# A change to a kernel

A Trainium2 kernel in raw Bass. Each change is traced through the code before it is run; then its result is given, and at the end why.

## The inputs

From the reference program:

~~~python
D_MODEL = 1024
BATCH = 1
SEQ = 128
DEPTH = 2
DEC_BATCH = 1
DEC_SEQ = 512
PAST_LEN = 128
GRID_W = 64
N_MIXERS = 2
N_REC_LAYERS = (DEPTH + 1) // 2
N_ATTN_LAYERS = DEPTH // 2
N_MOD = 6
EPS = 1e-6
NEG_INF = -1e30
REC_HEADS = 8
REC_DK = D_MODEL // REC_HEADS
REC_DV = D_MODEL // REC_HEADS
REC_CHUNK = 64
ATTN_HEADS = 16
ATTN_KV_HEADS = 4
ATTN_GROUPS = ATTN_HEADS // ATTN_KV_HEADS
HEAD_DIM = D_MODEL // ATTN_HEADS
WINDOW = 128
ATTN_SCALE = HEAD_DIM ** -0.5
ROPE_BASE = 10000.0
PEER_HEADS = 8
PEER_NKEYS = 128
PEER_EXPERTS = PEER_NKEYS * PEER_NKEYS
PEER_TOPK = 16
PEER_DQ = 256
PEER_DQ_HALF = PEER_DQ // 2
PEER_TOKEN_BLOCK = 128
kernel_name = 'hgrn2_swa_peer_diffusion_step'
_drawn_inputs = setup_inputs
def setup_inputs(seed: int = 0) -> dict:
    key = jax.random.key(seed)
    ks = jax.random.split(key, 23)
    D = D_MODEL
    nrm = lambda k, shape, s: jax.random.normal(k, shape, jnp.float32) * s
    return {
        'x_prompt': nrm(ks[0], (BATCH, SEQ, D), 1.0),
        'x_sample': nrm(ks[1], (DEC_BATCH, DEC_SEQ, D), 1.0),
        'c': nrm(ks[2], (DEC_BATCH, D), 1.0),
        'state_rec': nrm(ks[3], (DEC_BATCH, N_REC_LAYERS, 2, REC_HEADS, REC_DK, REC_DV), 0.5),
        'cache_k': nrm(ks[4], (DEC_BATCH, N_ATTN_LAYERS, PAST_LEN, ATTN_KV_HEADS, HEAD_DIM), 1.0),
        'cache_v': nrm(ks[5], (DEC_BATCH, N_ATTN_LAYERS, PAST_LEN, ATTN_KV_HEADS, HEAD_DIM), 1.0),
        'c_ctx': nrm(ks[6], (D,), 1.0),
        'norm_w': 1.0 + nrm(ks[7], (DEPTH, 2, D), 0.02),
        'ada_w': nrm(ks[8], (DEPTH, D, N_MOD * D), 0.5 * D ** -0.5),
        'ada_b': nrm(ks[9], (DEPTH, N_MOD * D), 0.02),
        'rec_w_in': nrm(ks[10], (N_REC_LAYERS, D, 5 * D), D ** -0.5),
        'rec_lb': nrm(ks[11], (N_REC_LAYERS, 2, REC_HEADS * REC_DK), 0.5),
        'rec_gn_w': 1.0 + nrm(ks[12], (N_REC_LAYERS, REC_DV), 0.02),
        'rec_w_out': nrm(ks[13], (N_REC_LAYERS, D, D), D ** -0.5),
        'attn_w_qkv': nrm(ks[14], (N_ATTN_LAYERS, D, (ATTN_HEADS + 2 * ATTN_KV_HEADS) * HEAD_DIM), D ** -0.5),
        'attn_qn_w': 1.0 + nrm(ks[15], (N_ATTN_LAYERS, HEAD_DIM), 0.02),
        'attn_kn_w': 1.0 + nrm(ks[16], (N_ATTN_LAYERS, HEAD_DIM), 0.02),
        'attn_sink': nrm(ks[17], (N_ATTN_LAYERS, ATTN_HEADS), 1.0),
        'attn_w_out': nrm(ks[18], (N_ATTN_LAYERS, ATTN_HEADS * HEAD_DIM, D), (ATTN_HEADS * HEAD_DIM) ** -0.5),
        'peer_w_q': nrm(ks[19], (DEPTH, D, PEER_HEADS * PEER_DQ), D ** -0.5),
        'peer_keys': nrm(ks[20], (DEPTH, PEER_HEADS, 2, PEER_NKEYS, PEER_DQ_HALF), PEER_DQ_HALF ** -0.5),
        'peer_u': nrm(ks[21], (DEPTH, PEER_EXPERTS, D), D ** -0.5),
        'peer_v': nrm(ks[22], (DEPTH, PEER_EXPERTS, D), PEER_HEADS ** -0.5),
    }
def setup_inputs(seed=0):
    import zlib
    import numpy as np
    out = dict(_drawn_inputs(seed))
    spreads = {}
    factors = {'state_rec': 8.0,
     'cache_k': 3.689,
     'cache_v': 2.963,
     'rec_gn_w': 8.0,
     'attn_qn_w': 8.0,
     'attn_sink': 64.0}
    for name, (base, spread) in spreads.items():
        noise = np.random.default_rng([zlib.crc32(name.encode()), seed]).standard_normal(out[name].shape)
        drawn = base * np.exp(spread * noise) if base else spread * noise
        out[name] = __import__('jax').numpy.asarray(drawn.astype(out[name].dtype))
    for name, factor in factors.items():
        out[name] = (out[name] * factor).astype(out[name].dtype)
    return out
~~~

## The kernel

This version passes the check below. Parts that the changes do not touch are left out, as marked.

~~~python
from contextlib import ExitStack
import numpy as np
import concourse.bass as bass
from concourse import mybir
P = 128
D = 1024
KD = D // P
CTX, LAT = 128, 512
T = CTX + LAT
NT = T // P
NMOD = 6
RH = 8
AH, AKV, HD = 16, 4, 64
HALFT = T // 2
BANK = 512
C0 = BANK - CTX
EPS = 1e-6
NEG = -1e30
LEVELS = 7
PH, NK, TK = 8, 128, 16
# ... lines 21 to 28 left out
ds = bass.ds
def segments():
    return ((slice(0, CTX), slice(C0, BANK)), (slice(CTX, T), slice(BANK, BANK + LAT)))
class Modulation:
# ... lines 33 to 36 left out
        self.nc, self.cst, self.ada_w, self.adab_in, self.modT = nc, cst, ada_w, adab_in, modT
        self.wst = [sb(f"ada_wst{s}", [P, KD, 512]) for s in range(2)]
# ... lines 39 to 50 left out
    def sp(self, sp, n, s):
        sp.wait_ge(self.rowp, n + 1)
        sp.dma_start(self.wst[s][:], self.ada_w[n]).then_inc(self.w_in[s], 16)
# ... lines 54 to 102 left out
class Norm:
    def __init__(self, nc, ctx, cst, tag, modT, which, sq, hT, sum_ps):
        sem = lambda n: nc.alloc_semaphore(n + tag)
        self.nc, self.cst, self.modT, self.which = nc, cst, modT, which
        self.sq, self.hT, self.sum_ps = sq, hT, sum_ps
        self.rstd = ctx.enter_context(nc.sbuf_tensor("rstd" + tag, [P, T], F32))
        self.gain = ctx.enter_context(nc.sbuf_tensor("gain" + tag, [P, KD, 2], F32))
        self.squares = sem("norm_squares")
# ... lines 111 to 115 left out
    def act(self, act):
        nc = self.nc
        for k in range(KD):
            nc.scalar.activation(self.sq[:, k], self.cst.XT[:, k], ACT.Square).then_inc(self.squares, 1)
# ... lines 120 to 127 left out
    def pe(self, pe):
        nc = self.nc
        for k in range(KD):
            pe.wait_ge(self.squares, k + 1)
# ... lines 132 to 149 left out
def out_projection(nc, cst, w_out, yT, modT, tag):
    with nc.cleanup_on_exit(), ExitStack() as ctx:
        sem = lambda n: nc.alloc_semaphore(n + tag)
        wst = ctx.enter_context(nc.sbuf_tensor("wo_st" + tag, [P, 4, KD, P], F32))
        ps = [ctx.enter_context(nc.psum_tensor(f"wo_ps{s}" + tag, [P, 2 * BANK], F32)) for s in range(2)]
# ... lines 155 to 158 left out
        def _(sp):
            for m in range(KD):
                if m >= 4:
                    sp.wait_ge(prod, m - 3)
                sp.dma_start(wst[:, m % 4], w_out[m]).then_inc(w_in[m % 4], 16)
        @block.tensor
        def _(pe):
            for m in range(KD):
# ... lines 167 to 169 left out
                for k in range(KD):
                    for tok, col in segments():
                        last = nc.tensor.matmul(ps[m % 2][:, col], wst[:, m % 4, k, :], yT[:, k, tok],
# ... lines 173 to 175 left out
        def _(dve):
            for m in range(KD):
                dve.wait_ge(prod, m + 1)
                for c, (tok, col) in enumerate(segments()):
                    last = nc.vector.scalar_tensor_tensor(cst.XT[:, m, tok], ps[m % 2][:, col],
                                                          modT[:, 2 * KD + m, c:c + 1], cst.XT[:, m, tok],
                                                          op0=ALU.mult, op1=ALU.add)
                last.then_inc(psum_free, 1)
def rec_mixer(nc, cst, modT, w_in_d, gn_in, masks_in, st_in, st_out, yT):
    Q_, FF_, FB_, G_, V_ = range(5)
    with nc.cleanup_on_exit(), ExitStack() as ctx:
        sb = lambda n, s, d=F32: ctx.enter_context(nc.sbuf_tensor(n, s, d))
        sem = lambda n: nc.alloc_semaphore(n)
        hT = sb("rec_hT", [P, KD, T])
        ms = sb("rec_ms", [P, RH, T])
        wst = sb("rec_wst", [P, 5, KD, P])
        masks = sb("rec_masks", [P, 2 * LEVELS, P], I32)
# ... lines 193 to 199 left out
        tot = [sb(f"rec_tot{d}", [P, 2 * T]) for d in range(2)]
        acc = sb("rec_acc", [P, T])
        kt = [sb(f"rec_kt{d}", [P, NT, P]) for d in range(2)]
# ... lines 203 to 208 left out
        norm = Norm(nc, ctx, cst, "_rec", modT, 0, yT, hT, psA[0])
        small_in = sem("rec_small_in")
        wsem = [sem(f"rec_w_in{n}") for n in range(5)]
        proj = sem("rec_proj")
        psa_read = sem("rec_psa_read")
        zsem = sem("rec_z")
        zfree = sem("rec_zfree")
# ... lines 216 to 231 left out
        def _(sp):
            sp.dma_start(masks[:], masks_in).then_inc(small_in, 16)
            sp.dma_start(gn[:], gn_in).then_inc(small_in, 16)
            def head(h, first):
                for n in range(5):
                    if not first:
                        sp.wait_ge(proj, 5 * h + n - 4)
                    sp.dma_start(wst[:, n], w_in_d[h, n]).then_inc(wsem[n], 16)
                if not first:
# ... lines 241 to 249 left out
            with sp.Fori(1, RH) as h:
                head(h, False)
                store(h - 1)
            store(RH - 1)
            sp.wait_ge(st_sv, 32 * RH)
# ... lines 255 to 277 stand in the diff
                    a = slice(P * t, P * t + P)
                    last = nc.tensor.matmul(ps[:, C0 + P * t:C0 + P * t + P], lhs[:, a], rhs[:, a],
                                            start=True, stop=True)
# ... lines 281 to 290 stand in the diff
                        tiles(0, h, ksum, zz["q"])
                        continue
                    d, l = divmod(n - 1, LEVELS)
                    i = (n - 1) % 3
# ... lines 295 to 311 stand in the diff
                    for j in range(4):
                        t = (0 if j == 3 else j + 1) if d == 0 else (0 if j == 3 else 4 - j)
# ... lines 314 to 322 stand in the diff
                    a, o = slice(P * t, P * t + P), psB[n % 2][:, C0 + P * t:C0 + P * t + P]
                    last = nc.tensor.matmul(o, zz["v"][:, a], acc[:, a], start=True, stop=(t == 0))
                    if t > 0:
                        nc.tensor.matmul(o, st[:, 0, t - 1, :], qf[0][:, a], start=False, stop=False)
# ... lines 327 to 339 stand in the diff
            head(RH - 2, 0, RH - 1)
            head(RH - 1, 1, None)
        @block.scalar
# ... lines 343 to 352 stand in the diff
                        dst = zz["q" if n == Q_ else "g"]
                        nc.scalar.activation(dst[:], src, ACT.Silu)
                    elif n in (FF_, FB_):
                        nc.scalar.activation(zz[f"f{n - FF_}"][:], src, ACT.Sigmoid)
                        nc.scalar.activation(zz[f"k{n - FF_}"][:], src, ACT.Sigmoid, scale=-1.0)
# ... lines 358 to 375 stand in the diff
        @block.vector
        def _(dve):
            norm.dve(dve)
            dve.sem_inc(zfree, 2)
            dve.sem_inc(psb_read, 2)
            dve.wait_ge(small_in, 32)
            def build(h, s, n):
                zz = z[s]
                d, l = divmod(n - 1, LEVELS)
                i, H = (n - 1) % 3, 1 << l
                nb = T // H
                at = 2 * T - 2 * nb
# ... lines 388 to 390 left out
                if l == 0:
                    nc.vector.tensor_tensor(ql[i][:], zz["q"][:], zz[f"f{d}"][:], ALU.mult)
                else:
                    grow(d, l, q_src, ql[i], zz[f"k{d}"] if l == 1 else k_src, kl[i], zz)
                dve.drain().then_inc(lvl, 1)
            def grow(d, l, q_src, q_dst, k_src, k_dst, zz):
                H = 1 << l
# ... lines 398 to 407 stand in the diff
                    other = pair[:, :, 1 - e].unsqueeze(2).to_broadcast([P, nb, h2])
                    nc.vector.tensor_tensor(dv[:, :, e, :], sv[:, :, e, :], other, ALU.mult)
                    nc.vector.tensor_copy(dv[:, :, 1 - e, :], sv[:, :, 1 - e, :])
            def take(h, n):
                dve.wait_ge(full, NB * h + n + 1)
                dve.sem_inc(seen, 1)
                src = psB[n % 2][:, C0:C0 + T].rearrange("p (t x) -> p t x", x=P)
# ... lines 415 to 417 left out
                else:
                    nc.vector.copy_predicated(dst, masks[:, n - 1, :].unsqueeze(1).to_broadcast([P, NT, P]),
                                              src).then_inc(psb_read, 1)
                dve.drain()
            def head(h, s, last):
                zz = z[s]
                dve.wait_ge(zsem, h + 1)
                nc.vector.tensor_tensor(ksum[:], zz["k0"][:], zz["k1"][:], ALU.add)
                dve.drain().then_inc(lvl, 1)
                for n in range(1, 15):
                    build(h, s, n)
                    take(h, n - 1)
                    if n % LEVELS == 0:
                        d = n // LEVELS - 1
                        i = (n - 1) % 3
                        grow(d, LEVELS, ql[i], qf[d], kl[i], kf[d], zz)
                        dve.drain().then_inc(accr, 1)
                take(h, 14)
                for d in range(2):
                    n = TR0 + d
                    dve.wait_ge(full, NB * h + n + 1)
                    nc.vector.tensor_copy(kt[d][:].rearrange("p t x -> p (t x)"),
                                          psB[n % 2][:, C0:C0 + T]).then_inc(psb_read, 1)
# ... lines 441 to 447 left out
                for j in range(3):
                    for d in range(2):
                        t = j + 1 if d == 0 else 4 - j
                        decay = tot[d][:, 2 * T - 2 * NT + t:2 * T - 2 * NT + t + 1]
                        nc.vector.scalar_tensor_tensor(st[:, d, j + 1, :], st[:, d, j, :], decay,
                                                       psB[UU % 2][:, BANK * d + P * j:BANK * d + P * j + P],
                                                       op0=ALU.mult, op1=ALU.add)
# ... lines 455 to 459 left out
                nc.vector.tensor_copy(oT[:], psB[OO % 2][:, C0:C0 + T])
                nc.vector.tensor_tensor(yT[:, ds(h, 1), :].rearrange("p a t -> p (a t)"),
                                        psB[OO % 2][:, C0:C0 + T], zz["g"][:], ALU.mult)
# ... lines 463 to 465 left out
                dve.sem_inc(zfree, 1)
                dve.wait_ge(full, NB * h + NN + 1)
                nc.vector.tensor_scalar(ms[:, ds(h, 1), :].rearrange("p a t -> p (a t)"),
                                        psB[NN % 2][:, C0:C0 + T], 1.0 / P, EPS, ALU.mult, ALU.add)
# ... lines 470 to 472 left out
            with dve.Fori(1, RH // 2) as i:
# ... lines 474 to 477 left out
            nc.vector.scalar_tensor_tensor(yT[:], yT[:], gn[:, 0:1], ms[:], op0=ALU.mult, op1=ALU.mult)
def peer_scores(nc, cst, modT, wqk, h_hi, h_lo, vals, idxs, tag):
    NS = 2 * PH
    with nc.cleanup_on_exit(), ExitStack() as ctx:
        sb = lambda n, s, d=F32: ctx.enter_context(nc.sbuf_tensor(n + tag, s, d))
        sem = lambda n: nc.alloc_semaphore(n + tag)
        hT, sq = sb("ps_hT", [P, KD, T]), sb("ps_sq", [P, KD, T])
        wst = [sb(f"ps_wst{s}", [P, KD + 1, P]) for s in range(4)]
        qT = [sb(f"ps_qT{s}", [P, T]) for s in range(2)]
        sc = [sb(f"ps_sc{s}", [P, NT, P]) for s in range(2)]
        sc2 = sb("ps_sc2", [P, NT, P])
        v8, i8 = sb("ps_v8", [P, NT, TK]), sb("ps_i8", [P, NT, TK], U32)
# ... lines 490 to 501 left out
        def _(sp):
            for s in range(4):
                sp.dma_start(wst[s][:], wqk[s]).then_inc(w_in[s], 16)
            with sp.Fori(1, NS // 4) as i:
                for s in range(4):
                    sp.wait_ge(spr, 4 * i + s - 3)
                    sp.dma_start(wst[s][:], wqk[4 * i + s]).then_inc(w_in[s], 16)
# ... lines 509 to 540 left out
        def _(act):
# ... lines 542 to 544 left out
            nc.scalar.activation(h_hi[:], hT[:], ACT.Copy).then_inc(split, 1)
# ... lines 546 to 586 left out
class EarlyHidden:
    def __init__(self, nc, ctx, uT, h_hi, h_lo, hid, base, ps_slots, tag):
        sb = lambda n, s, d=F32: ctx.enter_context(nc.sbuf_tensor(n + tag, s, d))
        sem = lambda n: nc.alloc_semaphore(n + tag)
        self.nc, self.uT, self.h_hi, self.h_lo, self.hid, self.base = nc, uT, h_hi, h_lo, hid, base
# ... lines 592 to 598 left out
        self.u_in = [sem(f"eh_u_in{s}") for s in range(2)]
        self.uh = sem("eh_uh")
        self.ul = sem("eh_ul")
        self.hp = sem("eh_hp")
        self.hg = sem("eh_hg")
        self.sv = [sem(f"eh_sv{s}") for s in range(2)]
    def start_act(self, act):
        act.sem_inc(self.hg, self.nps)
        for s in range(2):
            act.sem_inc(self.sv[s], 16)
    def start_pe(self, pe):
        pe.sem_inc(self.hp, 2)
    def start_pool(self, pool):
        pool.sem_inc(self.ul, 2)
    def sp(self, sp, m, s):
        sp.wait_ge(self.ul, m + 1)
        sp.dma_start(self.ust[s][:], self.uT[self.base + m]).then_inc(self.u_in[s], 16)
    def take_high(self, act, m, rnd, s):
        act.wait_ge(self.u_in[s], 16 * rnd + 16)
        act.wait_ge(self.hp, m + 1)
        self.nc.scalar.activation(self.u_hi[s][:], self.ust[s][:], ACT.Copy).then_inc(self.uh, 1)
    def take_low(self, pool, m, s):
        pool.wait_ge(self.uh, m + 1)
        self.nc.gpsimd.tensor_tensor(self.u_lo[s][:], self.ust[s][:], self.u_hi[s][:],
                                     ALU.subtract).then_inc(self.ul, 1)
    def pe(self, pe, m, s):
        pe.wait_ge(self.ul, m + 3)
        pe.wait_ge(self.hg, m + 1)
        hidden_products(self.nc, self.psH[s % self.nps], self.u_hi[s], self.u_lo[s],
                        self.h_hi, self.h_lo).then_inc(self.hp, 1)
    def gelu(self, act, m, rnd, s):
        act.wait_ge(self.hp, m + 3)
        act.wait_ge(self.sv[s], 16 * rnd + 16)
        self.nc.scalar.activation(self.ge[s][:].rearrange("p (a x) -> p a x", a=2),
                                  self.psH[s % self.nps][:, :, 0:HALFT], ACT.Gelu).then_inc(self.hg, 1)
        act.drain()
        act.dma_start(self.hid[self.base + m], self.ge[s][:]).then_inc(self.sv[s], 16)
    def loop_sp(self, sp, tiles):
        with sp.Fori(0, tiles // 2) as i:
            for s in range(2):
                self.sp(sp, 2 * i + s, s)
    def loop_pool(self, pool, tiles):
        self.start_pool(pool)
        with pool.Fori(0, tiles // 2) as i:
# ... lines 643 to 647 left out
def hidden_products(nc, ps, hi, lo, h_hi, h_lo):
    prods = [(a, b, k) for k in range(KD) for a, b in ((hi, h_hi), (hi, h_lo), (lo, h_hi))]
    for m, (a, b, k) in enumerate(prods):
        for x in range(2):
            last = nc.tensor.matmul(ps[:, x, 0:HALFT], a[:, k, :], b[:, k, HALFT * x:HALFT * x + HALFT],
                                    start=(m == 0), stop=(m == len(prods) - 1))
    return last
def peer_select(nc, cst, vals, idxs, picks, early, before, per, tag, ada=None):
    W = PH * TK
    with nc.cleanup_on_exit(), ExitStack() as ctx:
# ... lines 658 to 668 left out
        ps = ctx.enter_context(nc.psum_tensor("sl_ps" + tag, [P, 3, W], F32))
# ... lines 670 to 673 left out
        eh = EarlyHidden(nc, ctx, *early, 2, "_sl" + tag)
        mod = Modulation(nc, ctx, cst, *ada, tag) if ada else None
        tiles = before + per * NT
        block = ctx.enter_context(nc.Block())
        @block.sync
        def _(sp):
# ... lines 680 to 685 left out
            for m in range(2, before):
                eh.sp(sp, m, m % 2)
            with sp.Fori(0, NT) as t:
                for x in range(per):
                    eh.sp(sp, before + per * t + x, x % 2)
# ... lines 691 to 696 left out
        def _(act):
# ... lines 698 to 707 left out
            for m in range(1, before - 1):
                step(m, m // 2, m % 2)
            with act.Fori(0, NT) as t:
                for x in range(per):
                    m0 = before - 1 + x
# ... lines 713 to 719 stand in the diff
                nc.scalar.activation(picks[:, :, ds(P * t, P)], ps[:], ACT.Copy).then_inc(taken, 1)
            for m in (tiles - 2, tiles - 1):
                eh.gelu(act, m, m // 2, m % 2)
            eh.finish(act, tiles)
        @block.tensor
        def _(pe):
# ... lines 726 to 731 left out
            for m in range(before):
                eh.pe(pe, m, m % 2)
            with pe.Fori(0, NT) as t:
                for x in range(per):
                    if mod:
                        mod.pe(pe, t + 1, 2 * t + 2 + x, x)
                    eh.pe(pe, before + per * t + x, x % 2)
                pe.wait_ge(rows, t + 1)
                pe.wait_ge(taken, t + 1)
                for j in range(3):
                    last = nc.tensor.transpose(ps[:, j, :], row[:, j, :], cst.ident[:])
                last.then_inc(trs, 1)
        @block.vector
        def _(dve):
# ... lines 746 to 750 left out
            with dve.Fori(0, NT) as t:
                nc.vector.tensor_copy(vt[:], vals[:, ds(t, 1)].rearrange("p o a k -> p (o a) k"))
                nc.vector.tensor_copy(it[:], idxs[:, ds(t, 1)].rearrange("p o a k -> p (o a) k"))
# ... lines 754 to 783 left out
                for j in range(2):
                    e4 = eq[j][:].rearrange("p (h k) a -> p h k a", k=TK)
                    nc.vector.tensor_tensor(e4, e4, it[:, PH * j:PH * j + PH, :].unsqueeze(2)
                                            .to_broadcast([P, PH, TK, TK]), ALU.mult)
# ... lines 788 to 796 left out
                nc.vector.tensor_tensor(row[:, 2, :].rearrange("p (h k) -> p h k", k=TK),
                                        ex[:].rearrange("p (h k) -> p h k", k=TK),
                                        den[:].unsqueeze(2).to_broadcast([P, PH, TK]), ALU.mult)
# ... lines 800 to 803 left out
def peer_gates(nc, cst, picks, gates, early, tag):
    TB, TU, TI = 32, 16, 8
    NBL, NU = T // TB, T // TU
    with nc.cleanup_on_exit(), ExitStack() as ctx:
# ... lines 808 to 816 left out
        ps = [ctx.enter_context(nc.psum_tensor(f"gt_ps{q}" + tag, [P, TI, NK], F32)) for q in range(3)]
# ... lines 818 to 826 left out
        def _(dve):
# ... lines 828 to 833 left out
            with dve.Fori(0, NU // 2) as i:
                for r in range(2):
# ... lines 836 to 843 left out
                    nc.vector.tensor_tensor(ohl[r][:], oh2[:], part[3], ALU.mult)
                    dve.drain().then_inc(oh, 1)
        @block.tensor
        def _(pe):
            pe.sem_inc(mm, 2)
            eh.start_pe(pe)
            with pe.Fori(0, NBL // 2) as i:
                for r in range(4):
                    pe.wait_ge(oh, 4 * i + r + 1)
                    for g in range(2):
                        c = 2 * r + g
                        pe.wait_ge(ev, 8 * i + LAST[c] + 4)
                        for x in range(TI):
                            o = ps[SLOT[c]][:, x, :]
# ... lines 858 to 867 left out
        def _(act):
            act.sem_inc(ev, 3)
            eh.start_act(act)
            def rows(i, s, first):
                if not first:
                    act.wait_ge(sv[s], 16 * i)
                for q in range(4):
                    if q % 2 == 0:
                        act.wait_ge(mm, 2 * (2 * i + s) + q // 2 + 3)
                    nc.scalar.activation(gs[s][:, :, 8 * q:8 * q + 8].rearrange("p j t -> p t j"),
                                         ps[SLOT[4 * s + q]][:], ACT.Copy).then_inc(ev, 1)
                act.drain()
                act.dma_start(gates[:, ds(2 * i + s, 1)].rearrange("p o j t -> p (o j t)"),
# ... lines 881 to 886 left out
            with act.Fori(1, NBL // 2) as i:
# ... lines 888 to 898 left out
def peer_experts(nc, cst, modT, uT, v, gates, hid, early, h_hi, h_lo, tag):
    J, TB = 4, 32
    NG = NK // J
    with nc.cleanup_on_exit(), ExitStack() as ctx:
# ... lines 903 to 908 left out
        gst = [sb(f"ex_gst{s}", [P, T // TB, J, TB]) for s in range(2)]
        est = [sb(f"ex_est{s}", [P, J, T]) for s in range(2)]
        u_hi = [sb(f"ex_uhi{s}", [P, KD, P], BF16) for s in range(2)]
        u_lo = [sb(f"ex_ulo{s}", [P, KD, P], BF16) for s in range(2)]
        v_hi = [sb(f"ex_vhi{s}", [P, J, KD, P], BF16) for s in range(2)]
        v_lo = [sb(f"ex_vlo{s}", [P, J, KD, P], BF16) for s in range(2)]
        ge = [sb(f"ex_ge{s}", [P, T]) for s in range(2)]
        gh = sb("ex_gh", [P, T])
        g_hi = [sb(f"ex_ghi{s}", [P, J, T], BF16) for s in range(2)]
        g_lo = [sb(f"ex_glo{s}", [P, J, T], BF16) for s in range(2)]
        psH = [pst(f"ex_psH{s}") for s in range(2)]
        psV = [pst(f"ex_psV{s}") for s in range(2)]
        u_in = [sem(f"ex_u_in{s}") for s in range(2)]
        v_in = [sem(f"ex_v_in{s}") for s in range(2)]
        g_in = [sem(f"ex_g_in{s}") for s in range(2)]
        uh, ul = sem("ex_uh"), sem("ex_ul")
        vh, vl = sem("ex_vh"), sem("ex_vl")
        hp, hg = sem("ex_hp"), sem("ex_hg")
# ... lines 927 to 967 stand in the diff
                    pe.wait_ge(hr, J * g + 3 * J)
                    pe.wait_ge(vl, J * g + J + 2)
                pe.wait_ge(vr, KD * g + k + 1)
                prods = [(a, b, q) for q in range(J) for a, b in ((v_hi, g_hi), (v_hi, g_lo), (v_lo, g_hi))]
                for m, (a, b, q) in enumerate(prods):
                    for x in range(2):
                        last = nc.tensor.matmul(psV[k % 2][:, x, 0:HALFT], a[s][:, q, k, :],
                                                b[s][:, q, HALFT * x:HALFT * x + HALFT],
                                                start=(m == 0), stop=(m == len(prods) - 1))
                last.then_inc(vp, 1)
            def group(g, s, is_early):
                for q in range(J):
                    if not is_early:
                        hidden(g, q)
                    output(g - 1, 2 * q, 1 - s)
# ... lines 983 to 1012 stand in the diff
                for q in range(J):
                    if not is_early:
                        if q < J - 1:
                            take_u(g, q + 1)
                        elif not last:
                            take_u(g + 1, 0)
# ... lines 1019 to 1038 stand in the diff
                nc.vector.tensor_tensor(v_lo[s][:, q], vst[q % 2][:], v_hi[s][:, q], ALU.subtract).then_inc(vl, 1)
            def gate(g, q, s, is_early):
                if q == 0:
                    dve.wait_ge(g_in[s], g_in_count(g, s, is_early))
                if is_early:
# ... lines 1044 to 1050 stand in the diff
                dve.wait_ge(vp, KD * g + KD)
                nc.vector.tensor_copy(g_hi[s][:, q], gh[:])
                dve.drain()
                nc.vector.tensor_tensor(g_lo[s][:, q], gh[:], g_hi[s][:, q], ALU.subtract)
                dve.drain().then_inc(hr, 1)
            def add_up(g, k):
# ... lines 1057 to 1059 left out
            def group(g, s, is_early, first=False, last=False):
                for q in range(J):
                    if not is_early:
                        if q < J - 1:
                            take_u(g, q + 1)
                        elif not last:
                            take_u(g + 1, 0)
                    gate(g, q, s, is_early)
                    take_v(g, q, s)
                    if not first:
                        add_up(g - 1, 2 * q)
                        add_up(g - 1, 2 * q + 1)
            dve.sem_inc(ul, 2)
# ... lines 1073 to 1089 stand in the diff
            for k in range(KD):
                for c, tok in ((0, slice(0, CTX)), (1, slice(CTX, T))):
                    nc.vector.scalar_tensor_tensor(cst.XT[:, k, tok], facc[:, k, tok], modT[:, 5 * KD + k, c:c + 1],
                                                   cst.XT[:, k, tok], op0=ALU.mult, op1=ALU.add)
            dve.drain()
# ... lines 1095 to 1100 stand in the diff
        with ExitStack() as c1:
            vals = c1.enter_context(nc.sbuf_tensor("vals" + tag, [P, NT, 2 * PH, TK], F32))
# ... lines 1103 to 1110 stand in the diff
KCOLS = 2 * P + LAT
def attn_project(nc, cst, modT, a, zT, ktp, vp):
    NZ = NQ + NKV
    with nc.cleanup_on_exit(), ExitStack() as ctx:
        sb = lambda n, s, d=F32: ctx.enter_context(nc.sbuf_tensor(n, s, d))
        sem = lambda n: nc.alloc_semaphore(n)
        hT = sb("ap_hT", [P, KD, T])
        wst = [sb(f"ap_wst{s}", [P, KD, P]) for s in range(2)]
# ... lines 1119 to 1129 left out
        norm = Norm(nc, ctx, cst, "_ap", modT, 0, zT[:, 0:KD, :], hT, psA[0])
# ... lines 1131 to 1149 left out
        def _(sp):
            for s in range(2):
                sp.dma_start(wst[s][:], a["wqk_att"][s]).then_inc(w_in[s], 16)
# ... lines 1153 to 1161 left out
            with sp.Fori(1, NZ // 2) as i:
                for s in range(2):
                    sp.wait_ge(pr, 2 * i + s - 1)
                    sp.dma_start(wst[s][:], a["wqk_att"][2 * i + s]).then_inc(w_in[s], 16)
# ... lines 1166 to 1172 left out
        def _(pe):
            norm.pe(pe)
            pe.wait_ge(c_in, 80)
            def project(i, s, first=False):
                n = 2 * i + s
                pe.wait_ge(w_in[s], 16 * i + 16)
                pe.wait_ge(zc, n + 1)
                for k in range(KD):
                    if first:
                        pe.wait_ge(norm.ready, k + 1)
                    for tok, col in segments():
                        last = nc.tensor.matmul(psA[s][:, col], wst[s][:, k, :], hT[:, k, tok],
                                                start=(k == 0), stop=(k == KD - 1))
                last.then_inc(pr, 1)
            def sums(n, s, first=False):
                pe.wait_ge(zc, n + 3)
                if not first:
                    pe.wait_ge(iv, n)
                for tok, col in segments():
                    last = nc.tensor.matmul(psB[:, col], heads[:], sqz[s][:, tok], start=True, stop=True)
# ... lines 1193 to 1445 left out
def program(nc, a, stage):
    with ExitStack() as ctx:
        sb = lambda n, s, d=F32: ctx.enter_context(nc.sbuf_tensor(n, s, d))
        cst = Const()
        cst.XT = sb("XT", [P, KD, T])
        cst.cond = sb("cond", [P, KD, 2])
        cst.ones = sb("ones", [P, P])
        cst.ident = sb("ident", [P, P])
        cst.normw = None
        normw = [sb(f"normw{l}", [P, 2, KD, 2]) for l in range(2)]
        cst.iota = sb("iota", [P, P])
# ... lines 1457 to 1480 left out
        cst.normw = normw[0]
# ... lines 1482 to 1485 left out
        if stage >= 2:
            gates = nc.dram_tensor("gates", [P, T // 32, NK, 32], F32, kind="Internal").ap()
            hid = nc.dram_tensor("hidden", [NK // 2, P, T], F32, kind="Internal").ap()
# ... lines 1489 to 1537 left out
def kernel(**inputs):
# ... lines 1539 to 1543 left out
    tok = np.concatenate([x["x_prompt"][0], x["x_sample"][0]], 0)
# ... lines 1545 to 1594 left out
~~~

## The check

Each version is built for the chip and then run in the instruction-level simulator with its race detector on. The run must end, and the outputs must be finite and agree with the reference within bounds. A version can fail by a data race, a semaphore race, a deadlock, NaN or inf, wrong values, a read of memory that it has not written, or a refusal by the build. The simulator fills memory that was never written with NaN and refuses most reads of bytes that still belong to an earlier tile.

## Change 1, to the kernel above

~~~diff
--- before.py
+++ after.py
@@ -255,23 +255,24 @@
         @block.tensor
         def _(pe):
             norm.pe(pe)
-            def project(h, n, first=False):
-                pe.wait_ge(wsem[n], 16 * h + 16)
-                pe.wait_ge(psa_read, 5 * h + max(n, 1))
+            def project(h, n, quarters=range(4), first=False):
                 ps = psA[n % 2]
                 if n == V_:
-                    for t in range(NT):
-                        for k in range(KD):
-                            last = nc.tensor.matmul(ps[:, C0 + P * t:C0 + P * t + P], hT[:, k, P * t:P * t + P],
-                                                    wst[:, n, k, :], start=(k == 0), stop=(k == KD - 1))
+                    prods = [(ps[:, C0 + P * t:C0 + P * t + P], hT[:, k, P * t:P * t + P], wst[:, n, k, :], k)
+                             for t in range(NT) for k in range(KD)]
                 else:
-                    for k in range(KD):
-                        if first:
+                    prods = [(ps[:, col], wst[:, n, k, :], hT[:, k, tok], k) for k in range(KD) for tok, col in segments()]
+                for f in quarters:
+                    if f == 0:
+                        pe.wait_ge(wsem[n], 16 * h + 16)
+                        pe.wait_ge(psa_read, 5 * h + max(n, 1))
+                    for m in range(f * len(prods) // 4, (f + 1) * len(prods) // 4):
+                        out, lhs, rhs, k = prods[m]
+                        if first and m % len(segments()) == 0:
                             pe.wait_ge(norm.ready, k + 1)
-                        for tok, col in segments():
-                            last = nc.tensor.matmul(ps[:, col], wst[:, n, k, :], hT[:, k, tok],
-                                                    start=(k == 0), stop=(k == KD - 1))
-                last.then_inc(proj, 1)
+                        last = nc.tensor.matmul(out, lhs, rhs, start=(k == 0), stop=(k == KD - 1))
+                    if f == 3:
+                        last.then_inc(proj, 1)
             def tiles(n, h, lhs, rhs, which=range(NT)):
                 ps = psB[n % 2]
                 for t in which:
@@ -281,10 +282,11 @@
                 last.then_inc(full, 1)
             def head(h, s, nxt):
                 zz = z[s]
-                todo = [0, 1, 2, 3, 4] if nxt is not None else []
+                def piece(n):
+                    if nxt is not None:
+                        project(nxt, n // 4, [n % 4])
                 for n in range(15):
-                    if n in (4, 9) and todo:
-                        project(nxt, todo.pop(0))
+                    piece(n)
                     pe.wait_ge(psb_read, NB * h + n + 1)
                     pe.wait_ge(lvl, 15 * h + n + 1)
                     if n == 0:
@@ -295,17 +297,15 @@
                     tiles(n, h, zz[f"k{d}"] if l == 0 else kl[i], ql[i])
                 for d in range(2):
                     n = TR0 + d
-                    if d == 1 and todo:
-                        project(nxt, todo.pop(0))
+                    piece(n)
                     pe.wait_ge(psb_read, NB * h + n + 1)
                     pe.wait_ge(accr, 3 * h + d + 1)
                     for t in range(NT):
                         last = nc.tensor.transpose(psB[n % 2][:, C0 + P * t:C0 + P * t + P],
                                                    kf[d][:, P * t:P * t + P], cst.ident[:])
                     last.then_inc(full, 1)
-                if todo:
-                    project(nxt, todo.pop(0))
                 n = UU
+                piece(n)
                 pe.wait_ge(psb_read, NB * h + n + 1)
                 pe.wait_ge(ktr, 2 * h + 2)
                 for d in range(2):
@@ -314,9 +314,8 @@
                         last = nc.tensor.matmul(psB[n % 2][:, BANK * d + P * j:BANK * d + P * j + P],
                                                 kt[d][:, t, :], zz["v"][:, P * t:P * t + P], start=True, stop=True)
                 last.then_inc(full, 1)
-                if todo:
-                    project(nxt, todo.pop(0))
                 n = OO
+                piece(n)
                 pe.wait_ge(psb_read, NB * h + n + 1)
                 pe.wait_ge(accr, 3 * h + 3)
                 for t in range(NT):
@@ -327,13 +326,14 @@
                         last = nc.tensor.matmul(o, st[:, 1, 4 - t, :], qf[1][:, a], start=False, stop=True)
                 last.then_inc(full, 1)
                 n = NN
+                piece(n)
                 pe.wait_ge(psb_read, NB * h + n + 1)
                 pe.wait_ge(osr, h + 1)
                 for tok, col in segments():
                     last = nc.tensor.matmul(psB[n % 2][:, col], cst.ones[:], osq[:, tok], start=True, stop=True)
                 last.then_inc(full, 1)
             for n in range(5):
-                project(0, n, n == 0)
+                project(0, n, first=(n == 0))
             with pe.Fori(0, RH // 2 - 1) as i:
                 head(2 * i, 0, 2 * i + 1)
                 head(2 * i + 1, 1, 2 * i + 2)
@@ -343,10 +343,11 @@
         def _(act):
             act.sem_inc(psa_read, 1)
             norm.act(act)
-            def evacuate(h, s):
+            def evacuate(h, s, parts):
                 zz = z[s]
-                act.wait_ge(zfree, h + 1)
-                for n in range(5):
+                for n in parts:
+                    if n == 0:
+                        act.wait_ge(zfree, h + 1)
                     act.wait_ge(proj, 5 * h + n + 1)
                     src = psA[n % 2][:, C0:C0 + T]
                     if n in (Q_, G_):
@@ -358,18 +359,20 @@
                     else:
                         nc.scalar.activation(zz["v"][:], src, ACT.Copy)
                     act.drain().then_inc(psa_read, 1)
-                act.sem_inc(zsem, 1)
+                if V_ in parts:
+                    act.sem_inc(zsem, 1)
             def squares(h):
                 act.wait_ge(otr, h + 1)
                 nc.scalar.activation(osq[:], oT[:], ACT.Square).then_inc(osr, 1)
-            evacuate(0, 0)
+            def both(h, s):
+                evacuate(h, s, [Q_, FF_, FB_, G_])
+                squares(h - 1)
+                evacuate(h, s, [V_])
+            evacuate(0, 0, range(5))
             with act.Fori(0, RH // 2 - 1) as i:
-                evacuate(2 * i + 1, 1)
-                squares(2 * i)
-                evacuate(2 * i + 2, 0)
-                squares(2 * i + 1)
-            evacuate(RH - 1, 1)
-            squares(RH - 2)
+                both(2 * i + 1, 1)
+                both(2 * i + 2, 0)
+            both(RH - 1, 1)
             squares(RH - 1)
             act.wait_ge(fin, 1)
             nc.scalar.activation(ms[:], ms[:], ACT.Sqrt).then_inc(fin, 1)
@@ -398,10 +401,7 @@
                 h2, nb = H // 2, T // H
                 prev = zz[f"f{d}"][:] if l == 1 else tot[d][:, 2 * T - 4 * nb:2 * T - 2 * nb]
                 pair = prev.rearrange("p (b e) -> p b e", e=2)
-                if l < LEVELS:
-                    nc.vector.tensor_tensor(tot[d][:, 2 * T - 2 * nb:2 * T - nb], pair[:, :, 0], pair[:, :, 1], ALU.mult)
-                else:
-                    nc.vector.tensor_tensor(tot[d][:, 2 * T - 2 * nb:2 * T - nb], pair[:, :, 0], pair[:, :, 1], ALU.mult)
+                nc.vector.tensor_tensor(tot[d][:, 2 * T - 2 * nb:2 * T - nb], pair[:, :, 0], pair[:, :, 1], ALU.mult)
                 for src, dst, e in ((q_src, q_dst, 1 - d), (k_src, k_dst, d)):
                     sv = src[:].rearrange("p (b e x) -> p b e x", e=2, x=h2)
                     dv = dst[:].rearrange("p (b e x) -> p b e x", e=2, x=h2)
@@ -713,7 +713,7 @@
                     step(m0 + per * t, m0 // 2 + per // 2 * t, m0 % 2)
                     if mod:
                         mod.act(act, 2 * t + 2 + x, x)
-                    if x == per // 2:
+                    if x == 1:
                         act.wait_ge(ex_in, t + 1)
                         nc.scalar.activation(ex[:], ex[:], ACT.Exp).then_inc(ex_out, 1)
                 act.wait_ge(trs, t + 2)
@@ -927,41 +927,41 @@
         hr = sem("ex_hr")
         vp, vr = sem("ex_vp"), sem("ex_vr")
         block = ctx.enter_context(nc.Block())
-        G_DMAS = 32
-        rounds = (early - 1) // 2
+        late = NG - early
+        rounds = (late - 1) // 2
         def g_in_count(g, s, is_early):
-            if is_early:
-                return G_DMAS // 2 * (g - s) + G_DMAS
-            before = (early + 1 - s) // 2
-            return G_DMAS * before + 8 * (g - s) - 16 * before + 16
+            late_s = (late + 1 - s) // 2
+            return 16 * (g - s) + 32 - 16 * late_s if is_early else 8 * (g - s) + 16
         @block.sync
         def _(sp):
             def group(g, s, is_early):
-                sp.wait_ge(hr, J * g + J)
-                sp.dma_start(gst[s][:], gates[:, :, ds(J * g, J), :]).then_inc(g_in[s], 16)
-                if is_early:
-                    sp.dma_start(est[s][:], hid[ds(J * g, J)].rearrange("j p t -> p j t")).then_inc(g_in[s], 16)
                 for q in range(J):
-                    n, u = J * g + q, J * (g - early) + q
+                    n = J * g + q
                     if not is_early:
-                        sp.wait_ge(ul, u + 1)
+                        sp.wait_ge(ul, n + 1)
                         sp.dma_start(ust[q % 2][:], uT[n]).then_inc(u_in[q % 2], 16)
                     sp.wait_ge(vl, n + 1)
                     sp.dma_start(vst[q % 2][:].rearrange("p k x -> p (k x)"), v[n]).then_inc(v_in[q % 2], 16)
-            group(0, 0, True)
+                    if q == 0:
+                        sp.wait_ge(hr, J * g + J)
+                        sp.dma_start(gst[s][:], gates[:, :, ds(J * g, J), :]).then_inc(g_in[s], 16)
+                        if is_early:
+                            sp.dma_start(est[s][:], hid[ds(J * (g - late), J)].rearrange("j p t -> p j t")
+                                         ).then_inc(g_in[s], 16)
+            group(0, 0, False)
             with sp.Fori(0, rounds) as i:
+                group(2 * i + 1, 1, False)
+                group(2 * i + 2, 0, False)
+            with sp.Fori(rounds, NG // 2 - 1) as i:
                 group(2 * i + 1, 1, True)
                 group(2 * i + 2, 0, True)
-            with sp.Fori(rounds, NG // 2 - 1) as i:
-                group(2 * i + 1, 1, False)
-                group(2 * i + 2, 0, False)
-            group(NG - 1, 1, False)
+            group(NG - 1, 1, True)
         @block.tensor
         def _(pe):
             def hidden(g, q):
-                u, s = J * (g - early) + q, q % 2
-                pe.wait_ge(ul, u + 3)
-                pe.wait_ge(hg, u + 1)
+                n, s = J * g + q, q % 2
+                pe.wait_ge(ul, n + 3)
+                pe.wait_ge(hg, n + 1)
                 hidden_products(nc, psH[s], u_hi[s], u_lo[s], h_hi, h_lo).then_inc(hp, 1)
             def output(g, k, s):
                 if k == 0:
@@ -983,30 +983,32 @@
                     output(g - 1, 2 * q + 1, 1 - s)
             pe.sem_inc(hp, 2)
             pe.sem_inc(vp, 2 * KD)
+            for q in range(J):
+                hidden(0, q)
             with pe.Fori(0, rounds) as i:
+                group(2 * i + 1, 1, False)
+                group(2 * i + 2, 0, False)
+            with pe.Fori(rounds, NG // 2 - 1) as i:
                 group(2 * i + 1, 1, True)
                 group(2 * i + 2, 0, True)
-            with pe.Fori(rounds, NG // 2 - 1) as i:
-                group(2 * i + 1, 1, False)
-                group(2 * i + 2, 0, False)
-            group(NG - 1, 1, False)
+            group(NG - 1, 1, True)
             for k in range(KD):
                 output(NG - 1, k, 1)
         @block.scalar
         def _(act):
             def take_u(g, q):
-                u, s = J * (g - early) + q, q % 2
-                act.wait_ge(u_in[s], 32 * (g - early) + 16 * (q // 2) + 16)
-                act.wait_ge(hp, u + 1)
+                s = q % 2
+                act.wait_ge(u_in[s], 16 * (2 * g + q // 2) + 16)
+                act.wait_ge(hp, J * g + q + 1)
                 nc.scalar.activation(u_hi[s][:], ust[s][:], ACT.Copy).then_inc(uh, 1)
             def take_v(g, q, s):
                 act.wait_ge(v_in[q % 2], 16 * (2 * g + q // 2) + 16)
                 act.wait_ge(vp, KD * g + KD)
                 nc.scalar.activation(v_hi[s][:, q], vst[q % 2][:], ACT.Copy).then_inc(vh, 1)
             def gelu(g, q):
-                u, s = J * (g - early) + q, q % 2
-                act.wait_ge(hp, u + 3)
-                act.wait_ge(hr, J * g + q + 2 * J - 1)
+                n, s = J * g + q, q % 2
+                act.wait_ge(hp, n + 3)
+                act.wait_ge(hr, n + 2 * J - 1)
                 nc.scalar.activation(ge[s][:].rearrange("p (a x) -> p a x", a=2), psH[s][:, :, 0:HALFT],
                                      ACT.Gelu).then_inc(hg, 1)
             def group(g, s, is_early, last=False):
@@ -1019,20 +1021,22 @@
                         gelu(g, q)
                     take_v(g, q, s)
             act.sem_inc(hg, 2)
-            group(0, 0, True)
-            with act.Fori(0, rounds) as i:
+            take_u(0, 0)
+            group(0, 0, False)
+            with act.Fori(0, rounds - 1) as i:
+                group(2 * i + 1, 1, False)
+                group(2 * i + 2, 0, False)
+            group(late - 2, 1, False)
+            group(late - 1, 0, False, last=True)
+            with act.Fori(rounds, NG // 2 - 1) as i:
                 group(2 * i + 1, 1, True)
                 group(2 * i + 2, 0, True)
-            take_u(early, 0)
-            with act.Fori(rounds, NG // 2 - 1) as i:
-                group(2 * i + 1, 1, False)
-                group(2 * i + 2, 0, False)
-            group(NG - 1, 1, False, last=True)
+            group(NG - 1, 1, True)
         @block.vector
         def _(dve):
             def take_u(g, q):
-                u, s = J * (g - early) + q, q % 2
-                dve.wait_ge(uh, u + 1)
+                s = q % 2
+                dve.wait_ge(uh, J * g + q + 1)
                 nc.vector.tensor_tensor(u_lo[s][:], ust[s][:], u_hi[s][:], ALU.subtract).then_inc(ul, 1)
             def take_v(g, q, s):
                 dve.wait_ge(vh, J * g + q + 1)
@@ -1044,7 +1048,7 @@
                     src = est[s][:, q, :]
                 else:
                     src = ge[q % 2][:]
-                    dve.wait_ge(hg, J * (g - early) + q + 3)
+                    dve.wait_ge(hg, J * g + q + 3)
                 nc.vector.tensor_tensor(gh[:].rearrange("p (b t) -> p b t", t=TB),
                                         src.rearrange("p (b t) -> p b t", t=TB), gst[s][:, :, q, :], ALU.mult)
                 dve.drain()
@@ -1073,17 +1077,18 @@
             dve.sem_inc(vl, 2)
             dve.sem_inc(hr, 2 * J)
             dve.sem_inc(vr, 2)
+            take_u(0, 0)
             nc.vector.memset(facc[:], 0.0)
-            dve.drain()
-            group(0, 0, True, first=True)
-            with dve.Fori(0, rounds) as i:
+            group(0, 0, False, first=True)
+            with dve.Fori(0, rounds - 1) as i:
+                group(2 * i + 1, 1, False)
+                group(2 * i + 2, 0, False)
+            group(late - 2, 1, False)
+            group(late - 1, 0, False, last=True)
+            with dve.Fori(rounds, NG // 2 - 1) as i:
                 group(2 * i + 1, 1, True)
                 group(2 * i + 2, 0, True)
-            take_u(early, 0)
-            with dve.Fori(rounds, NG // 2 - 1) as i:
-                group(2 * i + 1, 1, False)
-                group(2 * i + 2, 0, False)
-            group(NG - 1, 1, False, last=True)
+            group(NG - 1, 1, True)
             for k in range(KD):
                 add_up(NG - 1, k)
             dve.drain()
@@ -1095,6 +1100,7 @@
 def peer(nc, cst, modT, wqk, uT, v, gates, hid, tag, ada=None):
     before, per = (6, 2) if ada else (4, 4)
     picked = before + per * NT
+    early_u = uT[NK - picked - T // 32:]
     with ExitStack() as ctx:
         h_hi = ctx.enter_context(nc.sbuf_tensor("h_hi" + tag, [P, KD, T], BF16))
         h_lo = ctx.enter_context(nc.sbuf_tensor("h_lo" + tag, [P, KD, T], BF16))
@@ -1103,8 +1109,8 @@
             idxs = c1.enter_context(nc.sbuf_tensor("idxs" + tag, [P, NT, 2 * PH, TK], F32))
             picks = c1.enter_context(nc.sbuf_tensor("picks" + tag, [P, 3, T], F32))
             peer_scores(nc, cst, modT, wqk, h_hi, h_lo, vals, idxs, tag)
-            peer_select(nc, cst, vals, idxs, picks, (uT, h_hi, h_lo, hid, 0), before, per, tag, ada)
-            peer_gates(nc, cst, picks, gates, (uT, h_hi, h_lo, hid, picked), tag)
+            peer_select(nc, cst, vals, idxs, picks, (early_u, h_hi, h_lo, hid, 0), before, per, tag, ada)
+            peer_gates(nc, cst, picks, gates, (early_u, h_hi, h_lo, hid, picked), tag)
         peer_experts(nc, cst, modT, uT, v, gates, hid, (picked + T // 32) // 4, h_hi, h_lo, tag)
 NQ, NKV = AH * HD // P, AKV * HD // P
 KC0 = 2 * P
~~~

### Trace

1. Hunks in order.
 - rec `project`: takes `quarters`. It touches psA[0..1], wst and hT, with `wsem`, `psa_read`, `norm.ready` and `proj`.
 - rec PE `head`: `piece(n)` replaces `todo` and is placed before each psB step.
 - `project(0, n, first=...)`: a keyword replaces a position.
 - rec ACT: `evacuate` takes `parts`, and `both` puts `squares(h - 1)` before V. Semaphores are `zfree`, `proj`, `psa_read`, `zsem`, `otr` and `osr`.
 - `grow`: two identical branches become one.
 - `peer_select` ACT: the Exp moves from `x == per // 2` to `x == 1`.
 - - `peer_experts`: late groups run first, then early ones; `g_in_count` and the u-side counts are rewritten, the SP load order changes, and a DVE drain goes.
 - `peer`: `early_u` goes to both early stages.

2. `project` pieces. Non-V `prods` has 16 entries (8 k, 2 segments), so quarters of 4; V has 40, so quarters of 10. Do the quarters cover a projection once? 0-4-8-12-16 and 0-10-20-30-40 do. `last.then_inc(proj, 1)` occurs only at f == 3. For `first`, `m % 2 == 0` waits `norm.ready` at every new k, as before. Operand order: V keeps hT as stationary, the others keep wst. Closed.

3. Does an open accumulation group survive the psB work between quarters? The open groups sit in psA at columns 384:512 (bank 0) and 512:1024 (bank 1). The intervening matmuls and transposes write psB, another tensor. A `start` clears bits only in its own bank and quadrants, as the Trainium skill's PSUM page states. V's groups run one after another, and a later t's start clears the bits of finished groups but not their data. No clash arises.

4. Number of pieces. Five projections of four quarters are 20; the head has n = 0..14, two TR, UU, OO, NN. The constants are left out; with consecutive numbering they are 15..19, and the `NB * h + n + 1` counting of the steps agrees with that. So n = 16..19 are V's quarters, and G finishes at 15.

5. psA reuse. `pe.wait_ge(psa_read, 5 * h + max(n, 1))`, initial 1. For h = 1: n = 0 and 1 need 6, so all of head 0 is evacuated; n = 2 needs 7, Q evacuated; n = 3 needs 8, FF; n = 4 needs 9, FB. The waits stand at f == 0, ahead of the first write. Evacuation waits `proj` 5h+n+1, after the last quarter. No PE write meets an ACT read in a bank.

6. Does ACT's new order lock? PE in head 0 runs pieces of head 1. `both(1)` evacuates Q (zfree 2, initial), FF, FB, G (proj 9, piece 15), then waits `otr` 1. DVE supplies that after OO, and OO needs PE's piece 18 only, whose psa_read 9 is met. PE piece 19 ends V, then PE waits `osr` 1, given by squares(0). V is then evacuated and `zsem` becomes 2, for which DVE head 1 waits. PE head 1 piece 0 needs psa_read 11, met by V. A middle trip h = 4: zfree 5 comes from head 2 before its NN wait, and head 3's pieces follow the same order. Last: `both(7, 1)` runs with head(6, 0, 7), then squares(7); head 7 has no pieces. It runs through.

7. Weights: SP waits `proj` 5h+n-4, which is project(h-1, n) complete. In head 0 the first piece needs head 1's weights, which follow the prologue's projections only. In head h, piece 0 needs weights h+1, issued after store(h-1); the body of `store` and lines 241-249 are left out, so their waits are not visible. Results of head h-1 are available without weights h+1, so nothing printed makes a cycle.

8. z slots and osq. evacuate(h, s) overwrites z of head h-2 behind zfree h+1, checked at n == 0 before any of the parts, and the V part comes later on the same engine. osq is rewritten only after `otr`, which DVE reaches after its NN wait for the previous head. oT likewise is rewritten after that wait. Ordered.

9. Exp at x == 1. For per = 2 it is unchanged. For per = 4 ACT waits `ex_in` t+1 one step earlier. Might DVE need ACT's later steps of that trip? ACT has passed `trs` t+1 at the end of trip t-1, so the row buffer's transposes are done. The lines feeding `ex_in` (754-783) are left out; the printed EarlyHidden work shows no use of ex.

10. Experts, the split. With ada: picked 16, early 36/4 = 9, late 23, rounds 11. Without: picked 24, early 11, late 21, rounds 10. The late groups are 0, then 1..22 (or 1..20); early groups are 23..30 (or 21..30), then 31. ACT and DVE peel late-2 (s 1) and late-1 (s 0, `last=True`), so take_u(late, 0) never occurs. All five programs' lists agree.

11. Expert identity. `early_u` starts at 128-36 = 92 = 4·23, or 84 = 4·21. Row m of hid holds expert 92+m; gates continue at base `picked`. Group 23 reads hid from 4·0, group 31 from 32..35; in the other case 40..43 of 44. `v[n]` and `gates` keep n = J*g+q. The pairing is right, and i starts at `rounds`, so the index is never negative.

12. `g_in_count`. Late: g = 0 gives 16, g = 22 gives 192 = 12·16. Early, late 23: g = 23, s 1: 16·22+32-176 = 208 = 11·16+32. g = 24, s 0: 384+32-192 = 224 = 192+32. g = 31: 480+32-176 = 336 = 176+5·32. All are full totals; the Trainium skill's DMA page warns that, where two DMAs in flight share a semaphore, a smaller count can pass before one of them has fully landed.

13. Slot counts. take_u: u_in 16(2g+q//2)+16, two loads per group and slot. hp n+1 frees u_hi from hidden(n-2). hidden: ul n+3, hg n+1. gelu: hr n+7 means gate(n-2) read ge, since hr starts at 8 and late groups now count from 0. gate: hg n+3. gst and est: hr 4g+4 means group g-2's gates are done. Each fits.

14. SP order against a lock: u0, v0, gst0, u1, v1, u2, v2... u2 needs ul 3 (take_u(0,0), before the group). v2 needs vl 3, take_v(0,0) in DVE's q = 0. DVE's take_u(0,2) at q = 1 needs u2, which stands ahead of v2. take_u(0,3) at q = 2 needs v2 issued, satisfied. gst(g) follows v(4g), which needs take_v(g-1, 2); gate(g, 0) comes later. In the last groups u loads vanish and v4g needs the same. PE hidden(0..3) precedes group 1, whose output(0, 0) waits hr 12, DVE's group 0. No cycle.

15. The removed drain after `memset(facc)`: facc is first touched by add_up(0, ·) in group 1, and gate's `dve.drain()` lines in group 0 lie between. `take_u(0, 0)` beside the memset touches u_lo, ust and u_hi only. hid is complete before experts starts if `eh.finish` waits for its stores; its body is not printed, yet reads of hid now come later than before.

16. No fault appears. The riskiest new access is the split projection's write into psA amid evacuations, closed by `pe.wait_ge(psa_read, 5 * h + max(n, 1))` at f == 0; next is hid at `J * (g - late)`, matched by `early_u`. The remaining doubt lies in unprinted waits in rec SP and peer_select. The forecast is that the version should pass.

Verdict before the run: it passes the check (chance of passing: 88 in 100).

### Result

The version passed the check.

## Why change 1 passed

A near version read memory that it had not written, or went out of bounds:

~~~text
RuntimeError: Attempt to read data for sbuf tensor ex_ulo0_p0 (id: 139) accessed memory that's potentially conflicting with
  - gt_gs1_p0 (line 808, 
~~~

From that version to this one (the hunks that bear on the fault; 10 others are left out):

~~~diff
--- before.py
+++ after.py
@@ -1078,4 +1078,5 @@
             dve.sem_inc(hr, 2 * J)
             dve.sem_inc(vr, 2)
+            take_u(0, 0)
             nc.vector.memset(facc[:], 0.0)
             group(0, 0, False, first=True)
~~~

The change starts with late groups, so group 0 has no earlier trip to prepare its first u tile. `group` only takes ahead: at q = 0 it calls `take_u(g, q + 1)`, that is `take_u(0, 1)`. The tile of expert 0 must be split before the group, on both engines: ACT's `take_u(0, 0)` writes `u_hi[0]`, and DVE's `take_u(0, 0)`, before the memset, writes `u_lo[0]`.

`ul` starts at 2 by `dve.sem_inc(ul, 2)`, and PE's `hidden(0, 0)` waits `ul` for 3. With the DVE line present, that third count comes from the write of `u_lo[0]`. Without it, the first increment comes from `take_u(0, 1)`, which writes `u_lo[1]`. That call can proceed: SP's second load needs `ul` 2, ACT's second copy needs `hp` 2, and both are starting values. PE then passes its wait and reads `u_lo[0]` unwritten.

The one hunk printed between the near version and this one adds this DVE call; ten others are left out. Its message names `ex_ulo0_p0` over bytes still belonging to `gt_gs1_p0`; the reader is likely `hidden(0, 0)`, since the printed part names no instruction. The deciding rule is in the code: a count says how many splits happened, not which. The refusal itself is the simulator's stated check.

On a chip. No chip run of this version is shown, and a pass in the simulator leaves that open.

The trace in hindsight. The forecast was right. Step 14 came closest: it has `ul` 3 supplied by "take_u(0,0), before the group". It used that for deadlock only, and step 13 checked the counts without asking who first writes `u_lo[0]`; step 16 named psA as the riskiest access.

False steps. Step 10: "All five programs' lists agree"; `peer_experts` shows four: sync, tensor, scalar, vector. Step 6: "OO needs PE's piece 18 only, whose psa_read 9 is met"; OO also waits `psb_read` and `accr`, and the `psa_read` 9 wait stands at f == 0, which is piece 16. Piece 18 is f = 2 and waits for nothing.

Steps 7, 9 and 15 leaned on left-out lines (`store`, the `ex_in` source, `eh.finish`). The pass shows no fault there in the simulator.

To carry over. When a reordering makes a prefetching loop start with a different kind of group, check on each engine that the first tile's preparation was moved ahead of it. Then check that the first increment past the starting count comes from the write of the very slot being read.
